# A change to a kernel

A Trainium2 kernel in raw Bass. Each change is traced through the code before it is run; then its result is given, and at the end why.

## The inputs

From the reference program:

~~~python
D_MODEL = 1024
BATCH = 1
SEQ = 512
DEPTH = 2
N_EVEN = (DEPTH + 1) // 2
N_ODD = DEPTH // 2
D_FF = 2816
MIX_WIDTH = D_MODEL
HALF = MIX_WIDTH // 2
CONV_WIDTH = 4
RG_WIDTH = HALF
RG_BLOCKS = 8
RG_BLK = RG_WIDTH // RG_BLOCKS
RG_C = 8.0
ML_HEADS = 4
ML_DH = HALF // ML_HEADS
ML_CHUNK = 64
ML_NORM_EPS = 1e-6
RK_WIDTH = HALF
RK_HEADS = 8
RK_DH = RK_WIDTH // RK_HEADS
RK_DECAY_LORA = 32
RK_A_LORA = 32
RK_G_LORA = 64
RK_NORM_EPS = 64e-5
GLA_HEADS = 4
GLA_DK = 64
GLA_DV = HALF // GLA_HEADS
GLA_GATE_LORA = 16
GLA_TAU = 16.0
GLA_CHUNK = 64
GLA_NORM_EPS = 1e-5
DEEPNORM_ALPHA = (2.0 * DEPTH) ** 0.25
DEEPNORM_BETA = (8.0 * DEPTH) ** -0.25
LN_EPS = 1e-5
EVEN_SIZES = (RG_WIDTH, RG_WIDTH, 2 * HALF, HALF, HALF, 2 * ML_HEADS)
EVEN_IN = sum(EVEN_SIZES)
RK_SIZES = (RK_WIDTH, RK_WIDTH, RK_WIDTH, RK_DECAY_LORA, RK_A_LORA, RK_G_LORA)
RK_IN = sum(RK_SIZES)
GLA_SIZES = (GLA_HEADS * GLA_DK, GLA_HEADS * GLA_DK, HALF, GLA_GATE_LORA, HALF)
GRID_W = 64
NA_KH = 8
def setup_inputs(seed=0):
    out = dict(first_inputs(seed))
    for name, value in second_inputs(seed + 1).items():
        if name != "x":
            out[name + "_2"] = value
    return out
def setup_inputs(seed=0):
    import zlib
    import numpy as np
    out = dict(_drawn_inputs(seed))
    spreads = {}
    factors = {'mem_norm_g_2': 2.716}
    for name, (base, spread) in spreads.items():
        noise = np.random.default_rng([zlib.crc32(name.encode()), seed]).standard_normal(out[name].shape)
        drawn = base * np.exp(spread * noise) if base else spread * noise
        out[name] = __import__('jax').numpy.asarray(drawn.astype(out[name].dtype))
    for name, factor in factors.items():
        out[name] = (out[name] * factor).astype(out[name].dtype)
    return out
~~~

## The kernel

This version passes the check below. Parts that the changes do not touch are left out, as marked.

~~~python
from contextlib import ExitStack, nullcontext
import numpy as np
import concourse.bass as bass
from concourse import mybir
from dataclasses import dataclass
F32 = mybir.dt.float32
F32R = mybir.dt.float32r
ALU = mybir.AluOpType
ACT = mybir.ActivationFunctionType
AX_X = mybir.AxisListType.X
P = 128
S = 512
D = 1024
KT = D // P
DEPTH = 2
# ... lines 16 to 35 left out
    def __init__(self, sem, base=PRIME):
        self.sem, self.base = sem, base
    def at(self, n):
        return self.base + n
# ... lines 40 to 59 left out
def lay_out_weights(i):
    plan = stream_plan()
    out = np.zeros((len(plan), P, CHUNK), np.float32)
    at = 0
# ... lines 64 to 85 left out
    for l in range(DEPTH):
# ... lines 87 to 94 left out
        put(br)
        put(pairs(tiles_in(i["w_out_2"][l])))
        put(gated(i["w_up_2"][l]))
# ... lines 98 to 104 stand in the diff
def lay_out_memory_weights(i):
    tiles = [tiles_in(i["w_mem_kv_2"][l]) for l in range(DEPTH)]
    return np.ascontiguousarray(np.concatenate(tiles, 0).reshape(4 * DEPTH, P, KT * P))
# ... lines 108 to 119 left out
    at, out = 0, {}
# ... lines 121 to 129 left out
        at = start[name]
# ... lines 131 to 189 left out
    same = s // 64 == u // 64
    parts = [reset, same & (s < u), same & (s <= u), (s % 32) > np.arange(32)[None, :], np.eye(P) - same / 64]
    return np.concatenate(parts, 1).astype(np.float32)
def program(nc, t):
# ... lines 194 to 196 left out
    ctx = ExitStack()
    with ctx:
        def sb(name, shape, dt=F32, scope=ctx):
            return scope.enter_context(nc.sbuf_tensor(name, shape, dt))
        signals = {}
        def signal(name):
            if name not in signals:
                signals[name] = Signal(ctx.enter_context(nc.semaphore(name)))
            return signals[name]
        raw = sb("raw", [P, 2, CHUNK])
        w_hi = sb("w_hi", [P, 2, CHUNK], F32R)
        w_lo = sb("w_lo", [P, 2, CHUNK], F32R)
# ... lines 209 to 214 stand in the diff
        stats = sb("stats", [P, 2, S])
        const_names = list(constants())
        consts = sb("consts", [P, 2, P])
        first_block = ExitStack()
        mixer_consts = sb("mixer_consts", [P, len(const_names) - 2, P], F32, first_block)
        two_banks = ctx.enter_context(nc.psum_tensor("banks01", [P, 2 * S], F32))
        bank = [two_banks[:, 0:S], two_banks[:, S:]]
        bank += [ctx.enter_context(nc.psum_tensor(f"bank{b}", [P, S], F32)) for b in range(2, 8)]
        const = {name: consts[:, n, :] if n < 2 else mixer_consts[:, n - 2, :] for n, name in enumerate(const_names)}
        def col(name, n=0):
            return cols[:, col_at[name] + n:col_at[name] + n + 1]
        raw_loaded = [ctx.enter_context(nc.semaphore(f"raw_loaded{s}")) for s in range(2)]
        loads_done = ctx.enter_context(nc.semaphore("loads_done"))
        stores_done = ctx.enter_context(nc.semaphore("stores_done"))
        primed = ctx.enter_context(nc.semaphore("primed"))
        x_loaded = [ctx.enter_context(nc.semaphore(f"x_loaded{k}")) for k in range(KT)]
# ... lines 231 to 238 left out
        zsum_ready, mean_ready, centred = signal("zsum_ready"), signal("mean_ready"), signal("centred")
        lead_scaled, lead_shifted, var_ready = signal("lead_scaled"), signal("lead_shifted"), signal("var_ready")
        square_ready, square_used, scale_ready = signal("square_ready"), signal("square_used"), signal("scale_ready")
        scaled, x_ready, split_ready = signal("scaled"), signal("x_ready"), signal("split_ready")
        act_ready, product_ready, rounded = signal("act_ready"), signal("product_ready"), signal("rounded")
        rest_ready, z_ready = signal("rest_ready"), signal("z_ready")
        bank_free = [signal("bank_free0"), signal("bank_free1")]
        dve_chain, act_chain = signal("dve_chain"), signal("act_chain")
        gates_ready, decay_ready, inflow_ready, state_ready = (
            signal(n) for n in ("gates_ready", "decay_ready", "inflow_ready", "state_ready"))
        qk_ready, vt_ready, vt_psum, rows_ready, frame_ready, u_ready = (
            signal(n) for n in ("qk_ready", "vt_ready", "vt_psum", "rows_ready", "frame_ready", "u_ready"))
        score_ready, weight_arg, weight_ready, floor_ready, masked = (
# ... lines 252 to 261 stand in the diff
        columns_zero = signal("columns_zero")
        pool_zero, r_scaled = signal("pool_zero"), signal("r_scaled")
        conv_a, conv_b = signal("conv_a"), signal("conv_b")
        x_kept = nc.dram_tensor("x_kept", (P, KT, S), F32, kind="Internal").ap()
        x_stored = Signal(ctx.enter_context(nc.semaphore("x_stored")), 0)
        x_back = Signal(ctx.enter_context(nc.semaphore("x_back")), 0)
        gate_psum, branch_ready, o_rounded, o_ready = (signal(n) for n in ("gate_psum", "branch_ready", "o_rounded", "o_ready"))
# ... lines 269 to 272 left out
        bias_loaded = [Signal(ctx.enter_context(nc.semaphore(f"bias_loaded{n}")), 0) for n in range(2)]
        groups_loaded = [Signal(ctx.enter_context(nc.semaphore(f"groups_loaded{n}")), 0) for n in range(2)]
        stage_no = [0]
        def end_stage(**counts):
            for name, n in counts.items():
                signals[name].advance(n)
            stage_no[0] += 1
# ... lines 280 to 316 left out
        def linear(pe, out, s, at, kts, hi, lo, first=True, last=True, group=True):
# ... lines 318 to 388 left out
        def lead_vector(dve, n0):
            nb = norm[0]
            def centre(t, k):
                x = X[:, k, halves[t]]
                dve.tensor_tensor(x, x, bank[7 - t][:, 0:HS], ALU.subtract).then_inc(lead_shifted.sem, 1)
# ... lines 394 to 516 left out
        def centre_vector(dve, n, scale, b, before=BEFORE, shift=SHIFT):
# ... lines 518 to 549 left out
        def half_tiles(pe, nb, tiles, hi, lo, first, c=None):
# ... lines 551 to 1129 left out
                sums = sb(nm + "sums", [P, 2, S], F32, scope)
# ... lines 1131 to 1218 left out
        def even_mixer(l):
            n0 = c_next[0]
            c_next[0] = n0 + EVEN_TILES // 2
            with ExitStack() as scope:
# ... lines 1223 to 1225 left out
                def at(kb, *shape, rows=P):
                    n = int(np.prod(shape))
                    ap = arena[0:rows, kb * 256:kb * 256 + n]
                    return ap.rearrange("p (a b) -> p a b", b=shape[-1])
                U = at(0, 4, S)
# ... lines 1231 to 1466 left out
        def mlstm(at, U, QK, O, VT, fr, ucol):
# ... lines 1468 to 1477 left out
            with stage_block() as block:
# ... lines 1479 to 1486 left out
                    def scores(h):
                        pe.wait_ge(inflow_ready.sem, inflow_ready.at(ST * h))
                        for st in range(ST):
                            mm = pe.matmul(score_at(st), QK[:, 4 + h, st * P:(st + 1) * P], QK[:, h, span(st)],
                                           start=True, stop=True)
                        mm.then_inc(score_ready.sem, 1)
# ... lines 1493 to 1555 left out
                    def factor(h):
                        r = rs[:, h % 2, :]
                        act.wait_ge(square_used.sem, square_used.at(h + 1))
                        act.wait_ge(y_ready.sem, y_ready.at(h - 1))
                        act.activation(r, bank[3][:, :], ACT.Ln, bias=col("eps_ml")).then_inc(scale_ready.sem, 1)
                        act.wait_ge(scale_ready.sem, scale_ready.at(2 * h + 1))
                        act.activation(r, r, ACT.Exp, scale=-0.5).then_inc(scale_ready.sem, 1)
# ... lines 1563 to 1615 left out
                    def centre(h):
                        hb = H[:, h % 2, :]
                        dve.wait_ge(mean_ready.sem, mean_ready.at(h + 1))
                        dve.tensor_tensor(hb, hb, bank[3][:, :], ALU.subtract).then_inc(centred.sem, 1)
# ... lines 1620 to 1644 left out
                def _(pool):
                    def low(h):
# ... lines 1647 to 1662 left out
            end_stage(psum_ready=H4, score_ready=H4, weight_arg=H4, weight_ready=H4, inflow_ready=ST * H4, floor_ready=H4,
                      masked=ST * H4, attended=H4, gates_ready=H4, decay_ready=2 * H4, h_ready=H4, mean_ready=H4, centred=H4,
                      square_ready=H4, square_used=H4, scale_ready=2 * H4, y_ready=H4, rounded=H4, x_ready=4, rest_ready=H4,
                      split_ready=4, dve_chain=2 * H4)
        def odd_mixer(l):
            n0 = c_next[0]
            c_next[0] = n0 + ODD_TILES // 2
            with ExitStack() as scope:
                arena = sb("odd_arena", [P, 99 * 256], F32, scope)
                def at(kb, *shape, rows=P):
                    n = int(np.prod(shape))
                    ap = arena[0:rows, int(kb * 256):int(kb * 256) + n]
                    return ap if len(shape) == 1 else ap.rearrange("p (a b) -> p a b", b=shape[1])
                RK = at(0, 13, S)
# ... lines 1677 to 1683 left out
        def gla(n0, at, RK, one_less, OG, lora, scan_reset):
            n = ODD_TILES // 2 - 2
            C, NB, H4 = 64, S // P, 4
            NC = S // C
# ... lines 1688 to 1692 left out
            K2 = at(52, 2, S)
            VT = at(72, NB, S)
            K2T = at(80, 2, S)
            ST = at(84, NC + 1, 2 * P)
# ... lines 1697 to 1703 left out
            with stage_block(True) as block:
# ... lines 1705 to 1715 left out
                def _(pe):
# ... lines 1717 to 1749 left out
                    def scores(bb):
                        if bb:
                            pe.wait_ge(masked.sem, masked.at(1))
                        else:
                            pe.wait_ge(decay_ready.sem, decay_ready.at(3))
                        for b in (2 * bb, 2 * bb + 1):
                            for h in range(H4):
                                f, k, tok = slice(64 * (h % 2), 64 * (h % 2) + 64), h // 2, slice(b * P, (b + 1) * P)
                                to = 256 * (b % 2) + P * k
                                mm = pe.matmul(bank[6 + h % 2][:, to:to + P], GK[f, k, tok], GQ[f, k, tok],
                                               start=True, stop=True)
                        mm.then_inc(score_ready.sem, 1)
                    def key_values(bb):
# ... lines 1763 to 1765 left out
                        for b in (2 * bb, 2 * bb + 1):
                            for c in range(2):
                                tok = slice(C * c, C * c + C)
                                for h in range(H4):
                                    f, k = slice(64 * (h % 2), 64 * (h % 2) + 64), h // 2
                                    src = 256 * (b % 2) + P * k + 64 * (h % 2)
# ... lines 1772 to 1775 left out
                    def two_heads(k):
# ... lines 1777 to 1782 left out
                        for c in range(NC):
                            for r in range(2):
                                f, tok = slice(64 * r, 64 * r + 64), slice(c * C, (c + 1) * C)
# ... lines 1786 to 1867 left out
                def _(dve):
# ... lines 1869 to 1889 left out
                    def mask_scores(bb):
                        m = mask[:, :].bitcast(mybir.dt.uint32).unsqueeze(1).broadcast_to([P, 2, P])
                        dve.wait_ge(score_ready.sem, score_ready.at(bb + 1))
                        for b in (2 * bb, 2 * bb + 1):
                            for r in range(2):
                                src = bank[6 + r][:, 256 * (b % 2):256 * (b % 2) + 256]
# ... lines 1896 to 1898 left out
                    def states(bb):
                        dve.wait_ge(qk_ready.sem, qk_ready.at(bb + 1))
                        for c in range(4 * bb, 4 * bb + 4):
                            if c:
                                dve.wait_ge(state_ready.sem, state_ready.at(2 * c))
                            for k in range(2):
                                src = 256 * (c // 2 % 2) + P * k
# ... lines 1906 to 1954 left out
            end_stage(bank_free0=6, bank_free1=5, product_ready=1, psum_ready=1, vt_psum=NB + 2, decay_ready=3,
                      vt_ready=NB + 2, score_ready=2, qk_ready=2, masked=2, state_ready=2 * NC, attended=H4, act_chain=2,
                      gates_ready=5, frame_ready=2, dve_chain=2 + 13 + 3, **lead_counts())
        def rwkv(n0, at, RK, one_less, OG, GO, lora, reset):
            C, NB = 64, S // P
            NC = S // C
            kappa = float(np.exp(-0.5))
            KD, BI = at(26, 4, S), at(34, 4, S)
# ... lines 1963 to 1965 left out
            strict, incl, low = masks[:, 0:P], masks[:, P:2 * P], masks[:, 2 * P:2 * P + 32]
            half_centre = masks[:, 2 * P + 32:]
            BD = at(64, 8 * NB, C)
            rwkv_features(n0, at, RK, one_less, KD, BI, BV, GO, last, masks, kappa, lora, reset)
            rwkv_solve(at, KD, BI, BD, low, OG, GO)
            rwkv_chunks(at, RK, KD, BI, BV, BD, last, strict, incl, half_centre, lora)
# ... lines 1972 to 1989 stand in the diff
                                   start=k == 0, stop=k == KT - 1)
            else:
                for m in range(2):
                    out = bank[5 + 2 * l][:, m * M + v * P:m * M + (v + 1) * P]
# ... lines 1994 to 2000 stand in the diff
            bonus_in = [at(a, S) for a in (88, 90, 50, 52)]
            CP = BV
            LW, RN = BV, KD
            CI = CUM
            NORM_BANK = (2, 3, 6, 7)
            mem = raw[:, (n0 + 1) % 2, :].rearrange("p (k m) -> p k m", k=KT)
            GATE_BANKS = ((4, 5), (0, 1))
            hi, lo = x_parts()
            with stage_block() as block:
                @block.sync
                def _(sp):
# ... lines 2012 to 2016 left out
                    sp.dma_start(mem, t["mem"]).then_inc(mem_loaded, 16)
# ... lines 2018 to 2168 left out
        def rwkv_solve(at, KD, BI, BD, low, OG, GO):
            C, NB, H8 = 32, S // P, 8
            LT = at(72, 32, C)
            LS = at(76, C, C)
            T = two_banks[:, :].rearrange("p (s t) -> p s t", t=C)
# ... lines 2174 to 2176 left out
            TB, TA = at(56, 32, C), LS
            half_product = at(60, 32, C)
            mem = raw[:, (c_next[0] + 1) % 2, :].rearrange("p (k m) -> p k m", k=KT)
# ... lines 2180 to 2183 left out
            corner = [stats[:, 1, :].rearrange("p (h s) -> p h s", s=C), at(96, 16, C)]
            def rows(c):
                return slice(C * c, C * c + C)
            def cells(n):
                return slice(C * (n % 16), C * (n % 16) + C)
            with stage_block() as block:
                @block.sync
# ... lines 2191 to 2205 stand in the diff
                    sp.wait_ge(kv_used.sem, kv_used.at(KV - MEMORY_AHEAD))
                    c = c_next[0] + 1
                    fetch(sp, c - c % 2, 0, c % 2, CHUNK)
                    for l in range(DEPTH):
                        sp.wait_ge(kv_keys.sem, kv_keys.at(l + 1))
                        sp.dma_start(kv_kept[l, 0], keys[:, l, :]).then_inc(kv_stored, 16)
                @block.tensor
                def _(pe):
                    def memory_mean():
                        pe.wait_ge(mem_squared.sem, mem_squared.at(3))
                        for k in range(KT):
                            mm = pe.matmul(bank[3][:, 0:M], const["mean_d"], mem_sq[k], start=k == 0, stop=k == KT - 1)
                        mm.then_inc(mean_ready.sem, 1)
                    def memory_column():
                        pe.wait_ge(scale_ready.sem, scale_ready.at(2 * H4 + 2))
                        for m in range(2):
                            mm = pe.matmul(bank[3][:, M + m:M + m + 1], mfac[0:1, m * P:(m + 1) * P], const["ones"][0:1, 0:1],
                                           start=True, stop=True)
                        mm.then_inc(mean_ready.sem, 1)
                    def centre(h):
                        pe.wait_ge(centred.sem, centred.at(h))
                        pe.matmul(bank[5][:, :], const["centre_p"], OG[:, h, :], start=True, stop=True)\
                            .then_inc(mean_ready.sem, 1)
                    def mean_square(h):
                        pe.wait_ge(square_ready.sem, square_ready.at(h + 1))
# ... lines 2231 to 2278 stand in the diff
                        act.wait_ge(mean_ready.sem, mean_ready.at(h + 1))
                        act.wait_ge(square_used.sem, square_used.at(h - 1))
                        act.activation(sq[:, h % 2, :], bank[5][:, :], ACT.Square).then_inc(square_ready.sem, 1)
                        act.activation(OG[:, h, :], bank[5][:, :], ACT.Copy).then_inc(centred.sem, 1)
                    def factor(h):
                        r = rs[:, h % 2, :]
                        act.wait_ge(square_used.sem, square_used.at(h + 1))
                        act.wait_ge(y_ready.sem, y_ready.at(h - 1))
                        act.activation(r, bank[6 + h % 2][:, :], ACT.Ln, bias=col("eps_gla")).then_inc(scale_ready.sem, 1)
                        act.wait_ge(scale_ready.sem, scale_ready.at(2 * h + 1))
                        act.activation(r, r, ACT.Exp, scale=-0.5).then_inc(scale_ready.sem, 1)
                    def gain(h):
                        act.wait_ge(y_ready.sem, y_ready.at(h + 1))
# ... lines 2292 to 2304 stand in the diff
                        for ks, out in squares:
                            act.activation(out, out, ACT.Square).then_inc(mem_squared.sem, 1)
                    def memory_factor():
                        act.wait_ge(mean_ready.sem, mean_ready.at(H4 + 1))
                        act.wait_ge(y_ready.sem, y_ready.at(H4 - 1))
                        act.activation(mfac, bank[3][:, 0:M], ACT.Ln, bias=col("eps_rms")).then_inc(scale_ready.sem, 1)
                        act.wait_ge(scale_ready.sem, scale_ready.at(2 * H4 + 1))
                        act.activation(mfac, mfac, ACT.Exp, scale=-0.5).then_inc(scale_ready.sem, 1)
                    def memory_values(l):
                        for m in range(2):
                            ins = act.activation(values[:, l, m * M:(m + 1) * M], bank[5 + 2 * l][:, m * M:(m + 1) * M], ACT.Copy,
# ... lines 2316 to 2338 stand in the diff
                    act.activation(mcol, bank[3][:, M:M + 2], ACT.Copy).then_inc(z_ready.sem, 1)
                    act.wait_ge(z_ready.sem, z_ready.at(1))
                    act.wait_ge(kv_used.sem, kv_used.at(6 - MEMORY_AHEAD))
                    for l in range(DEPTH):
                        memory_values(l)
                    for m in range(2):
                        act.wait_ge(corner_psum.sem, corner_psum.at(m + 1))
# ... lines 2346 to 2348 left out
                        ins.then_inc(corner_copied.sem, 1)
                    for m in range(2):
                        act.wait_ge(corner_psum.sem, corner_psum.at(m + 3))
# ... lines 2352 to 2355 left out
                def _(pool):
                    for h in range(H4 + 1):
                        if h < H4:
                            pool.wait_ge(scale_ready.sem, scale_ready.at(2 * h + 2))
# ... lines 2360 to 2364 left out
                            pool.tensor_tensor(x_lo[:, 3 + h, :], OG[:, h - 1, :], x_hi[:, 3 + h, :].bitcast(F32), ALU.subtract)
                    pool.wait_ge(y_ready.sem, y_ready.at(H4))
                    pool.memset(BD[:, :, 0:C], 0.0).then_inc(pool_zero.sem, 1)
# ... lines 2368 to 2382 stand in the diff
                    ch.wait()
                    for i in range(C - 1):
                        rest = C - 1 - i
                        pr = prod[:, 0:(i + 1) * rest].rearrange("p (j s) -> p j s", s=rest)
                        ch.add(dve.tensor_tensor(pr, T[:, 0:i + 1, i:i + 1].broadcast_to([P, i + 1, rest]),
                                                 LS[:, i:i + 1, i + 1:C].broadcast_to([P, i + 1, rest]), ALU.mult))
# ... lines 2389 to 2391 left out
                    dve.wait_ge(pool_zero.sem, pool_zero.at(1))
                    dve.transpose(TB[:, :, :].rearrange("p h t -> p t h"), T[:, :, :].rearrange("p s t -> p t s"))\
                        .then_inc(inverse_ready.sem, 1)
                    dve.transpose(TA[:, :, :].rearrange("p h s -> p s h"), T[:, :, :]).then_inc(inverse_ready.sem, 1)
                    dve.wait_ge(inverse_ready.sem, inverse_ready.at(1))
                    for c in range(4):
                        dve.tensor_copy(BD[rows(c), :, rows(c % 2)], TB[rows(c), :, :])
                    dve.wait_ge(kv_used.sem, kv_used.at(KV - MEMORY_AHEAD))
                    dve.wait_ge(scale_ready.sem, scale_ready.at(2 * H4 + 2))
                    for l in range(DEPTH):
                        if l:
                            dve.wait_ge(corner_psum.sem, corner_psum.at(2))
# ... lines 2404 to 2410 stand in the diff
            ident = const["identity"]
            M, A1, A2 = at(56, H8, P), at(60, H8, P), at(50, H8, P)
            KDT, VT, BT, KT2, U, SA = (at(72 + 2 * n, S) for n in range(6))
            B2, K2, W1 = (at(84 + 2 * n, 4, P) for n in range(3))
            ST = at(90, NC + 1, 4 * 64)
# ... lines 2416 to 2423 left out
            def rows(c):
                return slice(C * c, C * c + C)
            def wide_bank(b):
                return b[:, :].rearrange("p (k t) -> p k t", k=4)
            def cells(h):
                at = P * (h % 4) + 64 * (h // 4)
                return slice(at, at + 64)
            def news(h):
                return bank[3 - 3 * (h // 4)]
            with stage_block() as block:
                @block.tensor
                def _(pe):
                    def scores(b, x):
                        tok = slice(b * P, (b + 1) * P)
                        lhs, lk, rhs, rk = ((RK, 4, KD, 0), (BI, 0, RK, 0), (RK, 4, RK, 0))[x]
                        for h in TURNS:
                            f, k = heads(h)
                            mm = pe.matmul(bank[2 * x + h // 4][:, (h % 4) * P:(h % 4) * P + P],
                                           lhs[f, lk + k, tok], rhs[f, rk + k, tok], start=True, stop=True)
                        mm.then_inc(score_ready.sem, 1)
                    def variance(b, part):
                        if part == 0:
                            pe.wait_ge(square_ready.sem, square_ready.at(b + 1))
                        ks = slice(2 * part, 2 * part + 2)
# ... lines 2448 to 2456 left out
                    def turn(b, x):
                        if b > 1 and x == 0:
                            pe.wait_ge(scale_ready.sem, scale_ready.at(2 * b - 2))
# ... lines 2460 to 2470 stand in the diff
                                mm = pe.transpose(out, (KD[:, k, tok], B2[:, k, :], K2[:, k, :])[x], ident)
# ... lines 2472 to 2481 stand in the diff
                        scores(b, 2)
                        pe.wait_ge(masked.sem, masked.at(3 * b + 1))
                        pe.wait_ge(vt_ready.sem, vt_ready.at(4 * b + 4))
                        for h in TURNS:
                            mm = pe.matmul(bank[0][:, cells(h)], M[:, h, :], VT[:, cells(h)], start=True, stop=True)
                        mm.then_inc(attended.sem, 1)
                        pe.wait_ge(masked.sem, masked.at(3 * b + 2))
# ... lines 2489 to 2556 left out
                    pe.wait_ge(scale_ready.sem, scale_ready.at(2 * NB - 2))
# ... lines 2558 to 2562 left out
                    part_of_output(pe, c_out, 1, range(4, KT), True)
                    pe.wait_ge(lo_ready.sem, PRIME + c_out + 2)
                    for i in (2, 3):
                        part_of_output(pe, c_out, i, range(4, KT), True)
# ... lines 2567 to 2574 stand in the diff
                            f = slice(64 * r, 64 * r + 64)
                            ins = act.activation(KD[f, :, b * P:(b + 1) * P],
                                                 bank[bk][f, :].rearrange("p (k t) -> p k t", k=4), ACT.Copy)
                        ins.then_inc(y_ready.sem, 1)
                    def square(b):
                        act.wait_ge(y_ready.sem, y_ready.at(b + 1))
                        act.activation(RK[:, 0:4, tokens(b)], KD[:, :, tokens(b)], ACT.Square).then_inc(square_ready.sem, 1)
                    def factor(b):
                        rs = RK[:, 4:8, tokens(b)]
                        act.wait_ge(square_used.sem, square_used.at(b + 1))
                        act.activation(rs, wide_bank(NORM), ACT.Ln, bias=col("eps_rk")).then_inc(scale_ready.sem, 1)
                        act.wait_ge(scale_ready.sem, scale_ready.at(2 * b + 1))
                        act.activation(rs, rs, ACT.Exp, scale=-0.5).then_inc(scale_ready.sem, 1)
                    def round_(b):
                        act.wait_ge(product_ready.sem, product_ready.at(b + 1))
# ... lines 2590 to 2601 stand in the diff
                        act.wait_ge(attended.sem, attended.at(3 * b + 1))
                        act.activation(U[:, :], bank[0][:, :], ACT.Copy).then_inc(u_ready.sem, 1)
                        act.wait_ge(attended.sem, attended.at(3 * b + 2))
                        for q in range(NC):
                            ins = act.activation(W1[:, :, rows(q)], bank[1 + q][:, 0:256].rearrange("p (k t) -> p k t", k=4),
# ... lines 2607 to 2622 left out
                    factor(NB - 1)
                    round_(NB - 1)
                @block.gpsimd
# ... lines 2626 to 2634 stand in the diff
                                e = last[:, k, NC * b:NC * b + NC].unsqueeze(2).broadcast_to([P, NC, C])
                                ins = pool.tensor_tensor(o, i, e, ALU.mult)
                            ins.then_inc(decay_ready.sem, 1)
                    def low(b):
                        pool.wait_ge(rounded.sem, rounded.at(b + 1))
                        pool.tensor_tensor(x_lo[:, 0:4, tokens(b)], KD[:, :, tokens(b)], x_hi[:, 0:4, tokens(b)].bitcast(F32),
# ... lines 2641 to 2711 left out
            end_stage(y_ready=NB, score_ready=3 * NB, vt_psum=4 * NB, decay_ready=2 * NB, vt_ready=4 * NB,
                      masked=3 * NB, attended=3 * NB, u_ready=2 * NB, state_ready=NC * NB + 1, qk_ready=NC * NB,
# ... lines 2714 to 2723 left out
        def next_vector(dve, work, gain, l, acc, n0):
            ln, nb = post[0] is None, post[0] or norm[0]
            def centre(t, k):
                x = X[:, k, halves[t]]
                dve.tensor_tensor(x, x, bank[7 - t][:, 0:HS], ALU.subtract).then_inc(lead_shifted.sem, 1)
# ... lines 2729 to 2741 left out
            def low(t, k):
# ... lines 2743 to 2876 left out
        def next_counts(more=True):
# ... lines 2878 to 2904 left out
        def post_tiles(pe, nb, tiles, hi, lo, first, c=None, used=0):
# ... lines 2906 to 2959 left out
        QA, KA, QB, KB, QM, VALUES_A, VALUES_B = 0, 3, 6, 9, 12, 14, 17
        M = 256
        SCALE = 64.0 ** -0.5
        def attention(l, work):
            n0 = c_next[0]
            NQ = 10
            with ExitStack() as scope:
# ... lines 2967 to 2971 left out
                Q = sb(f"a{l}_qkv", [P, 20, S], F32, scope)
# ... lines 2973 to 3174 left out
                        def turn(p):
                            pe.wait_ge(scaled.sem, scaled.at(2 * p + 2))
                            if p:
                                pe.wait_ge(u_ready.sem, u_ready.at(p))
                            else:
                                pe.wait_ge(vt_ready.sem, vt_ready.at(NT))
                            for r in range(2):
                                for j in range(width(p) // P):
                                    out = bank[2 + r][:, j * P:(j + 1) * P] if j < 4 else \
                                        bank[5][:, 256 * r + (j - 4) * P:256 * r + (j - 3) * P]
                                    mm = pe.transpose(out, SC[:, 2 * (p % 2) + r, j * P:(j + 1) * P], ident)
                            mm.then_inc(masked.sem, 1)
# ... lines 3187 to 3737 left out
        at = 64 * (b % 2)
# ... lines 3739 to 3749 left out
        at = np.broadcast_to(kr - r + 7, seen.shape), np.where(seen, key - col + 15, 0)
# ... lines 3751 to 3789 left out
~~~

## The check

Each version is built for the chip and then run in the instruction-level simulator with its race detector on. The run must end, and the outputs must be finite and agree with the reference within bounds. A version can fail by a data race, a semaphore race, a deadlock, NaN or inf, wrong values, a read of memory that it has not written, or a refusal by the build. The simulator fills memory that was never written with NaN and refuses most reads of bytes that still belong to an earlier tile. The race detector takes semaphore waits and drains, with what follows from them, as order. Queue order serves between TensorE's matmuls and transposes, except in the row-tile case below; on another engine it does not order a compute instruction's write after an earlier compute instruction's read, whatever the distance. It also counts as data races, when nothing orders them, two engines on one PSUM bank and 32-partition quadrant, reads included; two matmuls from different row tiles of one tiling mode into one bank and quadrant; and two Pool instructions in which different Q7 cores both read or both write the same 16 partitions, the cores being counted from each operand's start partition. A wait on an engine's compute instruction covers its earlier compute instructions. Most reads of SBUF or PSUM bytes last written under another tensor's name are refused, padding included.

## Change 1, to the kernel above

~~~diff
--- before.py
+++ after.py
@@ -98,7 +98,7 @@
         put(last_tiles_together(tiles_out(i["w_down_2"][l])))
     assert at == len(plan)
     return out
-MEMORY_BUFFERS = 1, 2, 0, 1, 2, 0, 1, 0
+MEMORY_BUFFERS = 1, 2, 3, 4, 5, 6, 0, 1
 MEMORY_AHEAD = 2
 MEMORY_TILES = ((0, "k", 0), (0, "k", 1), (0, "v", 0), (0, "v", 1),
                 (1, "v", 0), (1, "v", 1), (1, "k", 0), (1, "k", 1))
@@ -209,6 +209,8 @@
         with ExitStack() as same_place:
             x_turned = sb("x_turned", [P, KT, S], F32R, same_place)
         X = sb("X", [P, KT, S])
+        with ExitStack() as same_place:
+            x_spare = sb("x_spare", [P, 2 * KT, S], F32, same_place)
         x_hi = sb("x_hi", [P, KT, S], F32R)
         x_lo = sb("x_lo", [P, KT, S], F32R)
         cols = sb("cols", [P, n_cols])
@@ -252,10 +254,11 @@
             signal(n) for n in ("score_ready", "weight_arg", "weight_ready", "floor_ready", "masked"))
         attended, h_ready, y_ready, pair_ready = (signal(n) for n in ("attended", "h_ready", "y_ready", "pair_ready"))
         corner_ready, corner_psum, corner_copied = (signal(n) for n in ("corner_ready", "corner_psum", "corner_copied"))
+        beside_ready = signal("beside_ready")
         mem_squared, mem_scaled, kv_used = signal("mem_squared"), signal("mem_scaled"), signal("kv_used")
         kv_values, kv_keys = signal("kv_values"), signal("kv_keys")
         mem_loaded = ctx.enter_context(nc.semaphore("mem_loaded"))
-        kv_loaded = [ctx.enter_context(nc.semaphore(f"kv_loaded{n}")) for n in range(3)]
+        kv_loaded = [ctx.enter_context(nc.semaphore(f"kv_loaded{n}")) for n in range(7)]
         kv_stored = ctx.enter_context(nc.semaphore("kv_stored"))
         kv_kept = nc.dram_tensor("kv_kept", (DEPTH, 2, P, 512), F32, kind="Internal").ap()
         inverse_ready, upper_ready = signal("inverse_ready"), signal("upper_ready")
@@ -1972,18 +1975,19 @@
         M = 256
         KV = 4 * DEPTH
         def kv_buffers(at):
-            return [at(72, KT * P), at(88, KT * P), at(50, KT * P)]
+            spare = [x_spare[:, k:k + 2, :].rearrange("p a b -> p (a b)") for k in (0, 2, KT, KT + 2)]
+            return [at(72, KT * P), at(88, KT * P), at(50, KT * P)] + spare
         def load_kv_tile(sp, at, n):
             l, kind, v = MEMORY_TILES[n]
             sp.dma_start(kv_buffers(at)[MEMORY_BUFFERS[n]], t["kv"][4 * l + 2 * (kind == "v") + v])\
                 .then_inc(kv_loaded[MEMORY_BUFFERS[n]], 16)
-        def kv_product(pe, at, mem, n):
+        def kv_product(pe, at, mem, n, ks=range(KT)):
             l, kind, v = MEMORY_TILES[n]
             b = MEMORY_BUFFERS[n]
             w = kv_buffers(at)[b]
             pe.wait_ge(kv_loaded[b], 16 * (MEMORY_BUFFERS[:n].count(b) + 1))
             if kind == "k":
-                for k in range(KT):
+                for k in ks:
                     if n == 0:
                         pe.wait_ge(mem_scaled.sem, mem_scaled.at(k + 1))
                     mm = pe.matmul(bank[4 + 2 * l][:, v * M:(v + 1) * M], w[:, k * P:(k + 1) * P], mem[:, k, :],
@@ -1994,7 +1998,8 @@
                     for k in range(KT):
                         mm = pe.matmul(out, mem[:, k, m * P:(m + 1) * P], w[:, k * P:(k + 1) * P],
                                        start=k == 0, stop=k == KT - 1)
-            mm.then_inc(kv_used.sem, 1)
+            if ks[-1] == KT - 1:
+                mm.then_inc(kv_used.sem, 1)
         def rwkv_features(n0, at, RK, one_less, KD, BI, BV, GO, last, masks, kappa, lora, reset):
             C = 64
             A, CUM, CE = at(72, 4, S), at(80, 4, S), at(92, 2, S)
@@ -2191,15 +2196,12 @@
                 def _(sp):
                     for ks, out in squares:
                         sp.dma_start(out, t["mem"][:, ks, :].rearrange("p k m -> p (k m)")).then_inc(mem_loaded, 16)
+                    for n in range(2, 6):
+                        load_kv_tile(sp, at, n)
                     sp.wait_ge(dve_chain.sem, dve_chain.at(1))
-                    load_kv_tile(sp, at, 2)
+                    load_kv_tile(sp, at, 6)
                     sp.wait_ge(square_used.sem, square_used.at(H4))
-                    load_kv_tile(sp, at, 3)
-                    sp.wait_ge(mean_ready.sem, mean_ready.at(H4 + 1))
-                    load_kv_tile(sp, at, 4)
-                    for n in (5, 6, 7):
-                        sp.wait_ge(kv_used.sem, kv_used.at((1, 2, 4)[n - 5]))
-                        load_kv_tile(sp, at, n)
+                    load_kv_tile(sp, at, 7)
                     for l in range(DEPTH):
                         sp.wait_ge(kv_values.sem, kv_values.at(l + 1))
                         sp.dma_start(kv_kept[l, 1], values[:, l, :]).then_inc(kv_stored, 16)
@@ -2231,48 +2233,65 @@
                         pe.wait_ge(scale_ready.sem, scale_ready.at(2 * h - 2))
                         pe.matmul(bank[6 + h % 2][:, :], const["mean_p"], sq[:, h % 2, :], start=True, stop=True)\
                             .then_inc(square_used.sem, 1)
-                    for b in range(NB):
-                        tok = slice(b * P, (b + 1) * P)
-                        pe.wait_ge(masked.sem, masked.at(2 * b - 2))
-                        pe.wait_ge(corner_ready.sem, corner_ready.at(b - 1))
-                        for k in range(4):
-                            for r in range(2):
-                                f = slice(64 * r, 64 * r + 64)
-                                mm = pe.matmul(bank[2 * (b % 2) + r][:, k * P:(k + 1) * P], KD[f, k, tok], BI[f, k, tok],
-                                               start=True, stop=True)
-                                if k == 3:
-                                    mm.then_inc(score_ready.sem, 1)
-                        centre(b)
-                        if b:
-                            mean_square(b - 1)
-                    mean_square(H4 - 1)
-                    pe.wait_ge(centred.sem, centred.at(H4))
-                    kv_product(pe, at, mem, 2)
-                    pe.wait_ge(masked.sem, masked.at(2 * NB))
-                    pe.wait_ge(corner_ready.sem, corner_ready.at(NB))
-                    memory_mean()
-                    kv_product(pe, at, mem, 3)
-                    pe.wait_ge(scale_ready.sem, scale_ready.at(2 * H4))
-                    kv_product(pe, at, mem, 4)
-                    memory_column()
-                    for n in (5, 6, 7):
-                        kv_product(pe, at, mem, n)
-                    pe.wait_ge(z_ready.sem, z_ready.at(1))
-                    pe.wait_ge(inverse_ready.sem, inverse_ready.at(1))
-                    for m in range(2):
+                    def scores(out, r, n, c, left):
+                        f = slice(64 * r, 64 * r + 64)
+                        tok = [slice(n // 4 * P + C * q, n // 4 * P + C * q + C) for q in (c, c - left)]
+                        return pe.matmul(out[rows(c), cells(n)], KD[f, n % 4, tok[0]], BI[f, n % 4, tok[1]],
+                                         start=True, stop=True)
+                    def diagonal(r):
+                        for n in range(16):
+                            for c in range(4):
+                                mm = scores(bank[r], r, n, c, 0)
+                        mm.then_inc(score_ready.sem, 1)
+                    def beside(r):
+                        for n in range(16):
+                            for c in (1, 3):
+                                mm = scores(bank[2 + r], r, n, c, 1)
+                        mm.then_inc(beside_ready.sem, 1)
+                    def corner_product(m):
                         for n in range(16 * m, 16 * m + 16):
                             for c in (0, 2):
-                                mm = pe.matmul(bank[2 + m][rows(c), cells(n)], corner[m][rows(c + 1), n % 16, :], TB[rows(c + 1), n, :],
-                                               start=True, stop=True)
+                                mm = pe.matmul(bank[2 + m][rows(c), cells(n)], corner[n // 4 % 2][rows(c + 1), 4 * (n // 8) + n % 4, :],
+                                               TB[rows(c + 1), n, :], start=True, stop=True)
                         mm.then_inc(corner_psum.sem, 1)
-                    pe.wait_ge(inverse_ready.sem, inverse_ready.at(2))
-                    for m in range(2):
+                    def corner_result(m):
                         pe.wait_ge(corner_copied.sem, corner_copied.at(m + 1))
                         for n in range(16 * m, 16 * m + 16):
                             for c in (0, 2):
                                 mm = pe.matmul(bank[m][rows(c), cells(n)], TA[rows(c), n, :], half_product[rows(c), n, :],
                                                start=True, stop=True)
                         mm.then_inc(corner_psum.sem, 1)
+                    diagonal(0)
+                    centre(0)
+                    diagonal(1)
+                    beside(0)
+                    centre(1)
+                    mean_square(0)
+                    beside(1)
+                    centre(2)
+                    mean_square(1)
+                    centre(3)
+                    mean_square(2)
+                    pe.wait_ge(centred.sem, centred.at(H4))
+                    kv_product(pe, at, mem, 2)
+                    mean_square(3)
+                    kv_product(pe, at, mem, 3)
+                    pe.wait_ge(corner_ready.sem, corner_ready.at(2))
+                    memory_mean()
+                    pe.wait_ge(scale_ready.sem, scale_ready.at(2 * H4))
+                    kv_product(pe, at, mem, 4)
+                    memory_column()
+                    kv_product(pe, at, mem, 5)
+                    kv_product(pe, at, mem, 6)
+                    pe.wait_ge(z_ready.sem, z_ready.at(1))
+                    pe.wait_ge(inverse_ready.sem, inverse_ready.at(1))
+                    for m in range(2):
+                        corner_product(m)
+                    kv_product(pe, at, mem, 7, range(0, 5))
+                    pe.wait_ge(inverse_ready.sem, inverse_ready.at(2))
+                    for m in range(2):
+                        corner_result(m)
+                    kv_product(pe, at, mem, 7, range(5, KT))
                 @block.scalar
                 def _(act):
                     def centre(h):
@@ -2292,13 +2311,11 @@
                         act.activation(OG[:, h, :], OG[:, h, :], ACT.Copy, scale=col("gla_norm_g", h)).then_inc(h_ready.sem, 1)
                         act.wait_ge(h_ready.sem, h_ready.at(h + 1))
                         act.activation(x_hi[:, 4 + h, :], OG[:, h, :], ACT.Copy).then_inc(rounded.sem, 1)
-                    def corners(b):
-                        act.wait_ge(masked.sem, masked.at(2 * b + 2))
-                        for r in range(2):
-                            for c in (1, 3):
-                                src = bank[2 * (b % 2) + r][rows(c), :].rearrange("p (h s) -> p h s", h=4)
-                                n = 8 * (b % 2) + 4 * r
-                                ins = act.activation(corner[b // 2][rows(c), n:n + 4, :], src[:, :, rows(c - 1)], ACT.Copy)
+                    def corners(r):
+                        act.wait_ge(beside_ready.sem, beside_ready.at(r + 1))
+                        for c in (1, 3):
+                            ins = act.activation(corner[r][rows(c), :, :],
+                                                 bank[2 + r][rows(c), :].rearrange("p (h s) -> p h s", s=C), ACT.Copy)
                         ins.then_inc(corner_ready.sem, 1)
                     def memory_squares():
                         act.wait_ge(mem_loaded, 64)
@@ -2316,23 +2333,25 @@
                                                  scale=mcol[:, m:m + 1])
                         ins.then_inc(kv_values.sem, 1)
                     act.preload_act_table_set(LOG_EXP)
-                    for h in range(H4 + 2):
-                        if h < H4:
-                            centre(h)
-                            corners(h)
-                        if h == 2:
-                            act.wait_ge(masked.sem, masked.at(2 * NB - 2))
-                            act.wait_ge(corner_ready.sem, corner_ready.at(NB - 1))
-                            act.activation(T.rearrange("p (a s) t -> p a (s t)", a=8),
-                                           const["identity"].unsqueeze(1).broadcast_to([P, 8, P]), ACT.Copy, scale=0.0)\
-                                .then_inc(columns_zero.sem, 1)
-                        elif h == 3:
-                            memory_squares()
-                        if 1 <= h <= H4:
-                            factor(h - 1)
-                        if h >= 2:
-                            gain(h - 2)
+                    centre(0)
+                    act.wait_ge(masked.sem, masked.at(2))
+                    act.activation(T.rearrange("p (a s) t -> p a (s t)", a=8),
+                                   const["identity"].unsqueeze(1).broadcast_to([P, 8, P]), ACT.Copy, scale=0.0)                        .then_inc(columns_zero.sem, 1)
+                    corners(0)
+                    centre(1)
+                    factor(0)
+                    centre(2)
+                    corners(1)
+                    centre(3)
+                    factor(1)
+                    factor(2)
+                    gain(0)
+                    memory_squares()
+                    factor(3)
+                    gain(1)
+                    gain(2)
                     memory_factor()
+                    gain(3)
                     c = c_next[0]
                     split_hi(act, c - c % 2, 0, c % 2, CHUNK)
                     act.wait_ge(mean_ready.sem, mean_ready.at(H4 + 2))
@@ -2368,15 +2387,12 @@
                 @block.vector
                 def _(dve):
                     ch = Chain(dve, dve_chain)
-                    for g in range(2 * NB):
-                        dve.wait_ge(score_ready.sem, score_ready.at(g + 1))
-                        for c in range(4):
-                            p = slice(C * c, C * c + C)
-                            src = bank[g % 4][p, :].rearrange("p (h s) -> p h s", h=4)[:, :, C * c:C * c + C]
-                            ins = dve.tensor_tensor(LT[p, 4 * g:4 * g + 4, :], src,
-                                                    low[p, :].unsqueeze(1).broadcast_to([C, 4, C]), ALU.mult)
-                        ins.then_inc(masked.sem, 1)
-                    dve.wait_ge(masked.sem, masked.at(2 * NB))
+                    for r in range(2):
+                        dve.wait_ge(score_ready.sem, score_ready.at(r + 1))
+                        dve.tensor_tensor(LT.rearrange("p (b r k) s -> p b r k s", r=2, k=4)[:, :, r, :, :],
+                                          bank[r][:, :].rearrange("p (b k s) -> p b k s", k=4, s=C),
+                                          low.unsqueeze(1).unsqueeze(1).broadcast_to([P, NB, 4, C]), ALU.mult)                            .then_inc(masked.sem, 1)
+                    dve.wait_ge(masked.sem, masked.at(2))
                     ch.add(dve.transpose(LS[:, :, :], LT[:, :, :].rearrange("p h s -> p s h")))
                     dve.wait_ge(columns_zero.sem, columns_zero.at(1))
                     ch.add(dve.memset(T[:, :, :].rearrange("p s t -> p (s t)")[:, 0::C + 1], 1.0))
@@ -2404,7 +2420,7 @@
                         dve.tensor_tensor(keys[:, l, :].rearrange("p (v m) -> p v m", m=M),
                                           bank[4 + 2 * l][:, :].rearrange("p (v m) -> p v m", m=M),
                                           mfac[:, 0:M].unsqueeze(1).broadcast_to([P, 2, M]), ALU.mult).then_inc(kv_keys.sem, 1)
-            end_stage(mem_squared=3, z_ready=1, kv_used=KV - MEMORY_AHEAD, kv_values=DEPTH, kv_keys=DEPTH, pool_zero=1, inverse_ready=2, corner_ready=NB, corner_psum=4, corner_copied=2, masked=2 * NB, score_ready=2 * NB, columns_zero=1, dve_chain=2 + 2 * (C - 1), mean_ready=H4 + 2, centred=H4,
+            end_stage(mem_squared=3, z_ready=1, kv_used=KV - MEMORY_AHEAD, kv_values=DEPTH, kv_keys=DEPTH, pool_zero=1, inverse_ready=2, corner_ready=2, corner_psum=4, corner_copied=2, masked=2, score_ready=2, beside_ready=2, columns_zero=1, dve_chain=2 + 2 * (C - 1), mean_ready=H4 + 2, centred=H4,
                       square_ready=H4, square_used=H4, scale_ready=2 * H4 + 2, y_ready=H4, h_ready=H4, rounded=H4, rest_ready=H4)
         def rwkv_chunks(at, RK, KD, BI, BV, BD, last, strict, incl, half_centre, lora):
             C, NB, H8, NC = 64, S // P, 8, 2
@@ -2460,11 +2476,13 @@
                         elif b > 1 and x == 1:
                             pe.wait_ge(product_ready.sem, product_ready.at(b - 1))
                         tok = slice(b * P, (b + 1) * P)
-                        if 1 <= x <= 2:
-                            pe.wait_ge(decay_ready.sem, decay_ready.at(2 * b + x))
-                        pe.wait_ge(vt_ready.sem, vt_ready.at(4 * b + x - 1))
+                        if x == 2:
+                            pe.wait_ge(decay_ready.sem, decay_ready.at(2 * b + 1))
+                        elif x == 1:
+                            pe.wait_ge(decay_ready.sem, decay_ready.at(2 * b + 2))
+                        pe.wait_ge(vt_ready.sem, vt_ready.at(4 * b + (0, 0, 1, 2)[x]))
                         for k in range(4):
-                            out = bank[6 + x % 2][:, k * P:(k + 1) * P]
+                            out = bank[7 if x == 1 else 6][:, k * P:(k + 1) * P]
                             if x == 3:
                                 mm = pe.matmul(out, RK[:, 8 + k, tok], half_centre, start=True, stop=True)
                             else:
@@ -2472,10 +2490,11 @@
                         mm.then_inc(vt_psum.sem, 1)
                     def before(b):
                         scores(b, 0)
-                        for x in range(3):
-                            turn(b, x)
+                        turn(b, 0)
+                        turn(b, 2)
                     def front(b):
                         turn(b, 3)
+                        turn(b, 1)
                         pe.wait_ge(y_ready.sem, y_ready.at(b))
                         scores(b, 1)
                         pe.wait_ge(state_ready.sem, state_ready.at(NC * b + 1))
@@ -2567,8 +2586,8 @@
                 @block.scalar
                 def _(act):
                     def turned(b, x):
-                        out, bk = ((KDT, 6), (BT, 7), (KT2, 6), (VT, 7))[x]
-                        act.wait_ge(vt_psum.sem, vt_psum.at(4 * b + x + 1))
+                        out, bk, n = ((KDT, 6, 1), (BT, 7, 4), (KT2, 6, 2), (VT, 6, 3))[x]
+                        act.wait_ge(vt_psum.sem, vt_psum.at(4 * b + n))
                         act.activation(out[:, :], bank[bk][:, :], ACT.Copy).then_inc(vt_ready.sem, 1)
                     def leave(b):
                         for r, bk in ((0, 5), (1, 2)):
@@ -2590,12 +2609,14 @@
                         act.activation(x_hi[:, 0:4, tokens(b)], KD[:, :, tokens(b)], ACT.Copy).then_inc(rounded.sem, 1)
                     act.preload_act_table_set(LOG_EXP)
                     for b in range(NB):
-                        for x in range(3 if b else 4):
-                            turned(b, x)
+                        turned(b, 0)
+                        turned(b, 2)
                         if b:
                             act.wait_ge(pair_ready.sem, pair_ready.at(b))
                             leave(b - 1)
-                            turned(b, 3)
+                        turned(b, 3)
+                        turned(b, 1)
+                        if b:
                             square(b - 1)
                         if b > 1:
                             round_(b - 2)
@@ -2626,9 +2647,9 @@
                 def _(pool):
                     def ends(b):
                         tok = slice(b * P, (b + 1) * P)
-                        if b:
-                            pool.wait_ge(vt_psum.sem, vt_psum.at(4 * b - 1))
-                        for out, src, off in ((B2, BI, 0), (K2, RK, 4)):
+                        for n, (out, src, off) in enumerate(((K2, RK, 4), (B2, BI, 0))):
+                            if b:
+                                pool.wait_ge(vt_psum.sem, vt_psum.at(4 * b - 2 + 2 * n))
                             for k in range(4):
                                 o = out[:, k, :].rearrange("p (c s) -> p c s", s=C)
                                 i = src[:, off + k, tok].rearrange("p (c s) -> p c s", s=C)
~~~

### Trace

1. The hunks in order.
 - `MEMORY_BUFFERS` becomes 1,2,3,4,5,6,0,1.
 - `x_spare` [P,16,S] F32 is a temporary after `X`, over the bytes of `x_hi` and `x_lo`.
 - `beside_ready` is new; `kv_loaded` grows to 7.
 - `kv_buffers` gains four slices; `kv_product` gains `ks` and a conditional increment.
 - The solve's SP loads lose several waits.
 - The PE splits scores into `diagonal` (banks 0,1) and `beside` (banks 2,3), re-indexes `corner`, and splits tile 7.
 - ACT `corners(r)` and its unrolled order change; DVE uses two mask instructions; `end_stage` counts change.
 - Chunks: turn order is 0,2,3,1, VT moves to bank 6, BT is late, K2 precedes B2 on Pool, and counts are remapped.

2. Place and name of `x_spare`. 16*512*4 = 32 KiB covers `x_hi` (16 KiB) then `x_lo`, so the peak does not grow. Slices k=0,2 are `x_hi` rows 0..3; k=8,10 are `x_lo` rows 0..3. Each holds 2*512 = 1024 = KT*P floats. The DMA writes under `x_spare` and `kv_product` reads under `x_spare`. Solve writes `x_hi[:, 4+h]` and `x_lo[:, 3+h]` with h=1..4, that is rows 4..7: disjoint. Chunks write `x_hi[:, 0:4, tokens(b)]` under its own name before `low(b)` reads it. The names hold.

3. Are the loads for n=2..5 ordered after their slots' old readers? They stand at the stage's start, beside the `squares` loads, which likewise carry no wait; the boundary inside `stage_block` is left out. Each slot 3..6 is loaded once and its product waits for 16. Buffer 0, at(72), is exactly the 4 KiB of `LT`; n=6 waits for dve_chain 1, the transpose that reads LT. Buffer 1 for n=7 keeps the old wait `square_used.at(H4)`, and the product waits for 32 on `kv_loaded[1]` (n=0 gave 16). The Trainium skill (DMA: Bandwidth & Descriptors) says only the full count shows landed data, and these waits use it.

4. Placement of `squares`, `mfac`, `values` and `keys` is left out. Old tiles after the fourth product used buffers 0 and 1; the new ones use the same two, so `values` meets no new tenant there. `keys` waits for all six products, and its l=1 half also for corner_psum 2, which now covers all reads of both corners.

5. Scores. For n=0, c=0, r=0: KD tokens 0:32 by BI tokens 0:32 into bank 0 partitions 0:32, columns 0:32. For n=15, c=3: token start 3*128+96, columns 480:512. Bank r receives only row tile r, so no bank and quadrant takes two row tiles in this pass. `beside` writes partitions 32:64 and 96:128 of bank 2+r, and ACT reads exactly those, after beside_ready r+1.

6. Mask. Bank columns are (b,k,s); the destination is LT index 8b+4r+k, equal to the old 4g+k with g=2b+r. `low` has 128 partitions and period 32, so one instruction serves all four quadrants. Each pattern needs at most three free dims, and one input is PSUM, one SBUF. It is a legal operand set.

7. Corner index. `corner[r]` cell is 4b+k. The product uses r=n//4%2 and 4*(n//8)+n%4. For n=13: b=1, r=1, k=1, cell 5; the score n'=5 has b=1, k=1. For n=31: r=1, cell 15. The values agree.

8. Bank reuse. T covers banks 0,1: zeroing waits masked 2, after both DVE reads. Bank 3: `memory_mean` waits corner_ready 2; `corner_product` waits z_ready, after ACT copied bank 3 into `mcol`. Bank 2 is freed by the same corner_ready. Bank 5 tile 2 waits centred 4; bank 7 tile 4 and bank 6 tile 6 stand behind scale_ready 8. Does splitting tile 7 break accumulation? k=0..4 opens bank 6 columns 256:512, then only banks 0,1 are written, then k=5..7 finishes. By the Trainium skill (PSUM — Partial Sum Buffer) first_mm clears one bank's bits, so bank 6 keeps its own. kv_used gets six increments, tiles 2..7, matching the SP, DVE and end counts.

9. Deadlock in solve. PE reaches diagonal(1) and beside(0) without needing ACT, so masked 2 and columns_zero come. ACT centre(3) needs square_used 2; PE issued mean_square(1) with scale_ready.at(0). mean_square(2) needs factor(0), already issued. factor(2) needs y 1; factor(3) needs y 2 and square_used 4, and PE mean_square(3) needs scale_ready 4 from factor(1). Pool's y(2) sits behind low(0), fed by gain(0); y(3) behind low(1), fed by gain(1). memory_factor needs y 3 and memory_mean, whose squares came earlier; gain(3) follows. PE corner_result waits on ACT copies that need kv_used 4, already issued. No cycle.

10. Chunks counts. vt_psum: x=0 gives 4b+1, x=2 4b+2, x=3 4b+3, x=1 4b+4; `turned` waits n=1,2,3,4 in the same order. PE waits vt_ready 4b, 4b+1, 4b+2 for bank 6 turns 0,2,3: each predecessor is copied. x=1 in bank 7 waits 4b, where BT of b-1 was copied. For b=2: 8, 9, 10, 8. The users' 4b+4 wait covers all four buffers.

11. Pool. K2(b) waits vt_psum 4b-2, which is turn(b-1,2); B2(b) waits 4b, which is turn(b-1,1). decay 2b+1 is K2, waited by x=2; 2b+2 is B2, waited by x=1. For b=3: waits 10 and 12, increments 7 and 8. B2(b) depends only on front(b-1), which needs the preceding B2, so this chain advances.

12. Could `variance(b-1)` now meet VT in bank 6? Its call site is left out, but it waits square_ready b, which ACT issues after turned(b,3) and turned(b,1). A call before turn(b,3) would have hung; after the wait both copies are complete. The x=0 turn keeps scale_ready 2b-2 and x=1 keeps product_ready b-1. Bank 7 now has fewer turns, and BT directly follows where VT stood.

13. End counts: masked 2, score_ready 2, beside_ready 2, corner_ready 2, mean_ready 6, scale_ready 10; dve_chain stays 2+62. All match the increments.

14. No fault follows from the printed lines. The riskiest new access is the unfenced load into `x_spare` over the input's split halves, resting on the stage boundary; the later remap of turns closes with the vt_ready and vt_psum waits. The forecast is a pass, with doubt left for the omitted placements.

Verdict before the run: it passes the check (chance of passing: 79 in 100).

### Result

The version passed the check. It also gave the right result on a Trainium2 chip.

## Why change 1 passed

A near version failed with a data race:

~~~text
PsumBankConflict: PSUM bank conflict (core 0): PE WRITE(banks01) and the earlier PE WRITE(banks01) both use PSUM bank 0, partitions 0-31, and nothing orders them: the earlier instruction is PE instruction #9061 and engine PE is only synchronized with PE instructions through #9048. PSUM collision: two Tensor Engine matmuls from different row tiles (stationary operands at SBUF partitions 0 and 64, tiling mode 64x32) write the same PSUM bank quadrant (partitions 0-31 and 0-31) without ordering. The PE array runs different row tiles of one tiling mode concurrently; on trn2 this is NRT error 1004 (PSUM_COLLISION) at 4 or more fp32 columns per matmul and silently wrong sums at 1-2 columns.
[cut]
~~~

From that version to this one:

~~~diff
--- before.py
+++ after.py
@@ -2234,24 +2234,24 @@
                         pe.matmul(bank[6 + h % 2][:, :], const["mean_p"], sq[:, h % 2, :], start=True, stop=True)\
                             .then_inc(square_used.sem, 1)
-                    def scores(out, n, c, left):
-                        f = slice(64 * (n // 4 % 2), 64 * (n // 4 % 2) + 64)
-                        tok = [slice(n // 8 * P + C * q, n // 8 * P + C * q + C) for q in (c, c - left)]
+                    def scores(out, r, n, c, left):
+                        f = slice(64 * r, 64 * r + 64)
+                        tok = [slice(n // 4 * P + C * q, n // 4 * P + C * q + C) for q in (c, c - left)]
                         return pe.matmul(out[rows(c), cells(n)], KD[f, n % 4, tok[0]], BI[f, n % 4, tok[1]],
                                          start=True, stop=True)
-                    def diagonal(m):
-                        for n in range(16 * m, 16 * m + 16):
+                    def diagonal(r):
+                        for n in range(16):
                             for c in range(4):
-                                mm = scores(bank[m], n, c, 0)
+                                mm = scores(bank[r], r, n, c, 0)
                         mm.then_inc(score_ready.sem, 1)
-                    def beside(m):
-                        for n in range(16 * m, 16 * m + 16):
+                    def beside(r):
+                        for n in range(16):
                             for c in (1, 3):
-                                mm = scores(bank[2 + m], n, c, 1)
+                                mm = scores(bank[2 + r], r, n, c, 1)
                         mm.then_inc(beside_ready.sem, 1)
                     def corner_product(m):
                         for n in range(16 * m, 16 * m + 16):
                             for c in (0, 2):
-                                mm = pe.matmul(bank[2 + m][rows(c), cells(n)], corner[m][rows(c + 1), n % 16, :], TB[rows(c + 1), n, :],
-                                               start=True, stop=True)
+                                mm = pe.matmul(bank[2 + m][rows(c), cells(n)], corner[n // 4 % 2][rows(c + 1), 4 * (n // 8) + n % 4, :],
+                                               TB[rows(c + 1), n, :], start=True, stop=True)
                         mm.then_inc(corner_psum.sem, 1)
                     def corner_result(m):
@@ -2312,9 +2312,9 @@
                         act.wait_ge(h_ready.sem, h_ready.at(h + 1))
                         act.activation(x_hi[:, 4 + h, :], OG[:, h, :], ACT.Copy).then_inc(rounded.sem, 1)
-                    def corners(m):
-                        act.wait_ge(beside_ready.sem, beside_ready.at(m + 1))
+                    def corners(r):
+                        act.wait_ge(beside_ready.sem, beside_ready.at(r + 1))
                         for c in (1, 3):
-                            ins = act.activation(corner[m][rows(c), :, :],
-                                                 bank[2 + m][rows(c), :].rearrange("p (h s) -> p h s", s=C), ACT.Copy)
+                            ins = act.activation(corner[r][rows(c), :, :],
+                                                 bank[2 + r][rows(c), :].rearrange("p (h s) -> p h s", s=C), ACT.Copy)
                         ins.then_inc(corner_ready.sem, 1)
                     def memory_squares():
@@ -2388,8 +2388,9 @@
                 def _(dve):
                     ch = Chain(dve, dve_chain)
-                    for m in range(2):
-                        dve.wait_ge(score_ready.sem, score_ready.at(m + 1))
-                        dve.tensor_tensor(LT[:, 16 * m:16 * m + 16, :], bank[m][:, :].rearrange("p (h s) -> p h s", s=C),
-                                          low.unsqueeze(1).broadcast_to([P, 16, C]), ALU.mult).then_inc(masked.sem, 1)
+                    for r in range(2):
+                        dve.wait_ge(score_ready.sem, score_ready.at(r + 1))
+                        dve.tensor_tensor(LT.rearrange("p (b r k) s -> p b r k s", r=2, k=4)[:, :, r, :, :],
+                                          bank[r][:, :].rearrange("p (b k s) -> p b k s", k=4, s=C),
+                                          low.unsqueeze(1).unsqueeze(1).broadcast_to([P, NB, 4, C]), ALU.mult)                            .then_inc(masked.sem, 1)
                     dve.wait_ge(masked.sem, masked.at(2))
                     ch.add(dve.transpose(LS[:, :, :], LT[:, :, :].rearrange("p h s -> p s h")))
~~~

The easiest place to break was the Tensor Engine's 32-row score products. Each `scores` call contracts over 64 partitions starting at `64 * r` and writes one 32-partition quadrant, `out[rows(c), cells(n)]`.

In the near version `f` followed `n // 4 % 2`, while `diagonal(m)` sent all of n = 16m..16m+15 to `bank[m]`. In bank 0, n = 0..3 used stationary partitions from 0 and n = 4..7 from 64, into the same quadrants with no wait between. Disjoint columns do not help. The message names this: row tiles at 0 and 64, tiling mode 64x32, bank 0, partitions 0-31.

In the passing version `mm = scores(bank[r], r, n, c, 0)` gives each bank one row tile, and `beside` does the same with `bank[2 + r]`. The other two hunks follow the new layout: the mask scatters bank r into LT cell 8b+4r+k, and `corners(r)` fills `corner[r]`, read back at `4 * (n // 8) + n % 4`.

The later 32-row products also hold. `corner_product` takes stationary rows 32 and 96 into quadrants 0 and 2, and `corner_result` takes rows 0 and 64 into quadrants 0 and 2.

The rule stands in the message and in the Trainium skill's PSUM page. The chip run gave the right result.

The trace in hindsight. Step 5 decided it: "Bank r receives only row tile r" is the property the near version lacked. It did not test the row tiles of `corner_product` and `corner_result`; they also hold.

Step 2 has a false detail: "`x_hi[:, 4+h]` and `x_lo[:, 3+h]` with h=1..4". For `x_hi`, h is 0..3 (`gain(0)` to `gain(3)`); only `x_lo` has 1..4. Rows 4..7 is right for both.

Steps 3, 4, 9, 12 and 14 rest partly on left-out lines: the stage boundary, the placement of small buffers, Pool's `y_ready` order and the call sites of `variance`. The pass settles these for the checker, and the chip run shows no harm.

To carry over. When score matmuls are cut into 32-partition outputs and regrouped over banks, list for each bank and quadrant the start partition of every stationary operand; two row tiles of one tiling mode must not meet there unordered, even at disjoint columns.
